# A change to a kernel

A Trainium2 kernel in raw Bass. Each change is traced through the code before it is run; then its result is given, and at the end why.

## The inputs

From the reference program:

~~~python
D_MODEL = 1024
BATCH = 1
SEQ = 256
DEPTH = 1
D_MIX = D_MODEL
D_CONV = D_MIX // 2
CONV_GROUPS = 8
D_GLA = D_MIX - D_CONV
GLA_HEADS = 4
HEAD_V = D_GLA // GLA_HEADS
HEAD_K = HEAD_V // 2
D_GLA_K = GLA_HEADS * HEAD_K
GATE_RANK = 16
GATE_NORMALIZER = 16.0
CHUNK = 64
D_FF = 2816
CONV_WIDTH = 3
EPS = 1e-6
SPLIT_SIZES = (D_CONV, D_CONV, D_CONV,
               D_GLA_K, D_GLA_K, D_GLA, D_GLA,
               GATE_RANK, GATE_RANK)
D_IN = sum(SPLIT_SIZES)
QBLK = 128
P_DIM = 256
MLA_HEADS = 8
Q_LORA = 256
KV_LORA = 128
NOPE_D = 64
ROPE_D = 32
V_D = 64
ROPE_THETA = 10000.0
ML_HEADS = 4
ML_HD = 128
ML_W = ML_HEADS * ML_HD
CONV_K = 4
MIX_W = MLA_HEADS * V_D + ML_W
IN_W = Q_LORA + KV_LORA + ROPE_D + ML_W + ML_W + ML_HEADS + ML_HEADS
N_GROUPS = 4
EXPERTS_PER_GROUP = 8
N_EXPERTS = N_GROUPS * EXPERTS_PER_GROUP
TOP_K = 2
D_EXPERT = 256
MOE_BLK = 128
_drawn_inputs = setup_inputs
def setup_inputs(seed=0):
    out = dict(first_inputs(seed))
    for name, value in second_inputs(seed + 1).items():
        if name != "x":
            out[name + "_2"] = value
    return out
def setup_inputs(seed=0):
    import zlib
    import numpy as np
    out = dict(_drawn_inputs(seed))
    spreads = {}
    factors = {'gate_bias_fwd': 2.871,
     'gate_bias_bwd': 2.804,
     'q_norm_g_2': 8.0,
     'kv_norm_g_2': 7.984,
     'conv_b_2': 3.882,
     'b_igate_2': 64.0,
     'mh_norm_g_2': 13.791,
     'ml_skip_2': 24.863,
     'b_router_group_2': 64.0,
     'b_router_expert_2': 42.057,
     'norm_ple_g_2': 64.0,
     'norm_ffn_g_2': 6.189}
    for name, (base, spread) in spreads.items():
        noise = np.random.default_rng([zlib.crc32(name.encode()), seed]).standard_normal(out[name].shape)
        drawn = base * np.exp(spread * noise) if base else spread * noise
        out[name] = jnp.asarray(drawn.astype(out[name].dtype))
    for name, factor in factors.items():
        out[name] = (out[name] * factor).astype(out[name].dtype)
    return out
~~~

## The kernel

This version passes the check below. Parts that the changes do not touch are left out, as marked.

~~~python
from contextlib import ExitStack
import numpy as np
import concourse.bass as bass
from concourse import mybir
F32 = mybir.dt.float32
F32R = mybir.dt.float32r
BF16 = mybir.dt.bfloat16
I32 = mybir.dt.int32
ALU = mybir.AluOpType
ACT = mybir.ActivationFunctionType
AX = mybir.AxisListType.X
P = 128
SEQ = 256
TB = SEQ // P
D = 1024
KD = D // P
# ... lines 17 to 19 left out
CH = 64
# ... lines 21 to 35 left out
COLS = 4
CAP = P // COLS
# ... lines 38 to 42 left out
UNIT = 4096
SLOTS = 6
# ... lines 45 to 47 left out
ROWS = (("norm_mix_pre", 8), ("norm_ffn_pre", 8), ("conv_a", 12), ("gate_bias_fwd", 2), ("gate_bias_bwd", 2),
        ("gla_head_norm", 1), ("norm_mix_g_2", 8), ("q_norm_g_2", 2), ("kv_norm_g_2", 1), ("conv_w_2", 16),
        ("conv_b_2", 4), ("mh_norm_g_2", 4), ("ml_skip_2", 4), ("norm_ffn_g_2", 8), ("norm_ple_g_2", 8))
def build(nc, a, out):
    with ExitStack() as ctx:
# ... lines 53 to 72 stand in the diff
            "dve_route": (("hmn_ready", 8), ("ym_ready", 2), ("rt_clear", 2), ("pT_ready", 1), ("gsub_ready", 1),
                          ("msub_ready", 1), ("sel_ready", 1)),
        }
        shared = {}
        for group, steps in STEPS.items():
            base = 0
# ... lines 79 to 81 left out
        def at(name, n):
            return n + shared[name][1] if name in shared else n
        def sig(name):
            name = shared[name][0] if name in shared else name
            if name not in sems:
                sems[name] = ctx.enter_context(nc.semaphore(name))
            return sems[name]
        def sb(name, shape, dt=F32):
# ... lines 90 to 100 stand in the diff
        ones = sb("ones", [P, P])
        zb = sb("zb", [P, 512], BF16)
        mask2 = sb("mask2", [P, 2, P])
        epsc = sb("epsc", [P, 1])
        prow = sb("prow", [P, P])
        par = sb("par", [P, P])
        stat = sb("stat", [P, 64])
        small = sb("small", [P, 48])
        cw = sb("cw", [P, 132])[:]
        arena_at = -(-nc.sbuf_base // 32) * 32
        NAR = 19072 - (arena_at // 4 + 19072) % 8
        arena = sb("arena", [P, NAR])
# ... lines 113 to 121 stand in the diff
            col[name] = NROW
            NROW += n
        off = [0]
# ... lines 125 to 129 left out
        def v3(t, a_):
            return t.rearrange("p (a b) -> p a b", a=a_)
        def v4(t, a_, b_):
            return t.rearrange("p (a b c) -> p a b c", a=a_, b=b_)
        yT = hT
        gbT = v3(take(1024), 4)
        mT = v3(take(4 * 258), 4)
        gcT = v3(take(1024), 4)
        cv = gcT
# ... lines 139 to 141 left out
        sgo = v3(take(1024), 4)
        zz = v3(take(1024), 2)
        t1 = v3(take(1024), 2)
        la = v3(take(1024), 2)
# ... lines 146 to 151 stand in the diff
        on = tmp
        tmpP = v4(take(512), 2, 2)
        S_st = v4(take(6 * 256), 6, 2)
        tot = v3(take(16), 2)
        dec = v3(take(16), 2)
        wlr = v3(take(48 * KD), KD)
# ... lines 158 to 165 stand in the diff
        wr = v3(take(288), KD)
        brt = take(36)
# ... lines 168 to 185 left out
        off[0] = FRONT
# ... lines 187 to 197 left out
        off[0] = KEEP
# ... lines 199 to 207 left out
        off[0] = KEEP + UNIT
# ... lines 209 to 213 left out
        off[0] = KEEP + 2 * UNIT
# ... lines 215 to 219 left out
        off[0] = FRONT
# ... lines 221 to 236 left out
        off[0] = ROUTE
# ... lines 238 to 279 left out
        def par_c(name, i, n=1):
            c = col[name] + i
            return par[:, c:c + n]
        w_in = a["w_in"][0].rearrange("(k p) n -> p k n", p=P)
        w_out = a["w_out"][0].rearrange("(k p) n -> p k n", p=P)
        w_up = a["w_up"][0].rearrange("(k p) n -> p k n", p=P)
# ... lines 286 to 292 stand in the diff
        wA = W[:, 5 * UNIT:6 * UNIT][:, 0:KD * 416].rearrange("p (k n) -> p k n", k=KD)
        PAN = [W[:, s * UNIT:(s + 1) * UNIT].rearrange("p (k n) -> p k n", k=KD) for s in range(SLOTS)]
        uq = W[:, 2 * UNIT:2 * UNIT + 1536].rearrange("p (k n) -> p k n", k=2)
        ukv = W[:, 2 * UNIT + 1536:2 * UNIT + 2560]
        wm = W[:, 3 * UNIT:3 * UNIT + 1536].rearrange("p (m h e) -> p m h e", m=3, h=M_HEADS)
# ... lines 298 to 308 stand in the diff
        @block.sync
        def _(sp):
            for b in range(TB):
                sp.dma_start(x_tok[:, b, :], a["x"][0, b * P:(b + 1) * P, :]).then_inc(sig("x_landed"), 16)
            sp.dma_start(wlr, a["w_lr"]).then_inc(sig("wlr_landed"), 16)
# ... lines 314 to 342 stand in the diff
                             (wr[:, :, 0:N_GRP], a["w_router_group_2"][0].rearrange("(k p) n -> p k n", p=P)),
                             (wr[:, :, N_GRP:36], a["w_router_expert_2"][0].rearrange("(k p) n -> p k n", p=P)),
                             (brt[:, 0:N_GRP], a["b_router_group_2"][0:1, :].broadcast_to([P, N_GRP])),
                             (brt[:, N_GRP:36], a["b_router_expert_2"][0:1, :].broadcast_to([P, N_EXP])),
# ... lines 347 to 350 left out
                sp.dma_start(dst, src).then_inc(sig("small_landed"), 16)
# ... lines 352 to 400 left out
        def _(pool):
# ... lines 402 to 418 left out
            pool.affine_select(out=mask2[:, :, 0:CH], in_=mask2[:, :, 0:CH], compare_op=ALU.is_ge, fill=0.0,
                               base=CH - 1, pattern=[[0, 2], [0, CH]], channel_multiplier=-1).then_inc(sig("mask_cut"), 1)
            pool.affine_select(out=mask2[:, :, CH:P], in_=mask2[:, :, CH:P], compare_op=ALU.is_ge, fill=0.0,
                               base=-CH, pattern=[[0, 2], [0, CH]], channel_multiplier=1).then_inc(sig("mask_cut"), 1)
# ... lines 423 to 467 left out
        def _(act):
            def link(ins, count=[0]):
                count[0] += 1
                ins.then_inc(sig("act_chain"), 1)
# ... lines 472 to 478 stand in the diff
                        act.wait_ge(sig("x_landed"), 32)
                    else:
                        act.wait_ge(sig("x_ready"), 2 * (r - 1) + b + 1)
                    link(act.activation(junk[:], x_tok[:, b, :], ACT.Square, scale=D ** -0.5,
# ... lines 483 to 485 left out
                    act.activation(stat[:, 4 * r + 2 + b:4 * r + 3 + b], stat[:, 4 * r + b:4 * r + b + 1], ACT.Sqrt,
                                   bias=epsc[:]).then_inc(sig("std_ready"), 1)
            def post_norm(r):
                for b in range(TB):
                    act.wait_ge(sig("y_done"), 2 * r + b + 1)
                    c = 40 + 4 * r + b
                    link(act.activation(junk[:], ps[:, 4 + 2 * b:6 + 2 * b, :], ACT.Square, scale=D ** -0.5,
                                        accum_out=stat[:, c:c + 1]))
                    act.activation(stat[:, c + 2:c + 3], stat[:, c:c + 1], ACT.Sqrt,
                                   bias=epsc[:]).then_inc(sig("ystd_ready"), 1)
# ... lines 496 to 503 stand in the diff
            link(act.activation(t1, zz, ACT.Abs))
            link(act.activation(t1, t1, ACT.Exp, scale=-1.0))
# ... lines 506 to 511 stand in the diff
            act.wait_ge(sig("cum_ready"), at("cum_ready", 1))
            act.activation(E1, cum, ACT.Exp, scale=1.0 / 16).then_inc(sig("exp_ready"), 1)
            act.activation(E2, cum, ACT.Exp, scale=-1.0 / 16).then_inc(sig("exp_ready"), 1)
# ... lines 515 to 536 stand in the diff
            norm(1)
            for j in range(4):
                b, h = divmod(j, 2)
                act.wait_ge(sig("hT_ready"), 4 + j + 1)
                o = (slice(None), slice(4 * h, 4 * h + 4), slice(b * P, b * P + P))
                act.copy(hT_hl[0][o], hT[o]).then_inc(sig("hT_high"), 1)
            def split_up(p, q, h):
                act.wait_ge(sig(f"up_landed{q}"), h * 32 + 32)
                for c in range(4):
                    if not (isinstance(p, int) and p == 0):
                        act.wait_ge(sig("up_used"), p * 4 + c - 3)
                    act.copy(w_up_hl[0][:, c], U[q][:, :, c // 2, (c % 2) * P:(c % 2 + 1) * P]).then_inc(sig("up_high"), 1)
            def conv_mlp(p, q, h, more=True):
# ... lines 550 to 555 left out
                for g, c in ((0, cgt[q]), (1, cvt[q])):
                    for i in range(2):
                        w = cwp[q][:, 6 * g + 3 * i + 1:6 * g + 3 * i + 2]
                        act.activation(c[:, i, :], ps[:, 2 * q + g, 256 * i:256 * i + 256], ACT.Copy,
                                       scale=w).then_inc(sig("centre_done"), 1)
                act.wait_ge(sig(f"down_landed{q}"), h * 16 + 16)
                for i in range(2):
                    if not (isinstance(p, int) and p == 0):
                        act.wait_ge(sig("down_used"), p * 2 + i)
                    act.copy(w_dn_hl[0][:, i], DN[q][:, i]).then_inc(sig("down_high"), 1)
                act.wait_ge(sig("tap_done"), p * 8 + 9)
                act.activation(gact[q], cgt[q], ACT.Silu).then_inc(sig("gact_ready"), 1)
                act.wait_ge(sig("uact_ready"), p + 2)
                act.copy(uact_hl[0][:, q], uact[q]).then_inc(sig("uact_high"), 1)
# ... lines 570 to 676 left out
            for b in range(TB):
# ... lines 678 to 683 left out
                for half in range(2):
                    act.wait_ge(sig("xo_ready"), 2 * b + half + 1)
                    o = (slice(None), b, slice(512 * half, 512 * half + 512))
                    act.activation(junk[:, 512 * half:512 * half + 512], x_tok[o], ACT.Square, scale=D ** -0.5,
                                   accum_out=small[:, 34 + 2 * b + half:35 + 2 * b + half]).then_inc(sig("xsq_ready"), 1)
                act.wait_ge(sig("ms_ready"), b + 1)
                act.activation(stat[:, 22 + b:23 + b], small[:, 38 + b:39 + b], ACT.Sqrt,
                               bias=epsc[:]).then_inc(sig("fstd_ready"), 1)
        @block.vector
        def _(dve):
            def link(ins, count=[0]):
                count[0] += 1
                ins.then_inc(sig("dve_chain"), 1)
                dve.wait_ge(sig("dve_chain"), count[0])
# ... lines 698 to 703 left out
            def norm(r, gain):
# ... lines 705 to 710 left out
                for j in range(4):
                    b, h = divmod(j, 2)
                    dve.wait_ge(sig("hT_done"), 4 * r + j + 1)
                    dve.tensor_tensor(hT[:, 4 * h:4 * h + 4, b * P:(b + 1) * P],
                                      ps[:, h, :].rearrange("p (k t) -> p k t", k=4),
                                      par_c(gain, 4 * h, 4).unsqueeze(2).broadcast_to([P, 4, P]),
                                      ALU.mult).then_inc(sig("hT_ready"), 1)
            def post_norm(r):
                dve.wait_ge(sig("gbc_landed"), 16 * (r + 1))
                for b in range(TB):
                    c = 42 + 4 * r + b
                    dve.wait_ge(sig("ystd_ready"), 2 * r + b + 1)
                    link(dve.reciprocal(stat[:, c:c + 1], stat[:, c:c + 1]))
                    link(dve.scalar_tensor_tensor(hn[:, b, :], ps[:, 4 + 2 * b:6 + 2 * b, :].rearrange("p a b -> p (a b)"),
# ... lines 725 to 730 stand in the diff
                                  par_c(name, 0, 2).unsqueeze(2).broadcast_to([P, 2, SEQ]), ALU.add).then_inc(sig("z_ready"), 1)
            dve.wait_ge(sig("z_ready"), at("z_ready", 2))
            dve.wait_ge(sig("ln_ready"), at("ln_ready", 1))
            link(dve.scalar_tensor_tensor(la, zz, 0.0, t1, ALU.min, ALU.subtract))
# ... lines 735 to 740 left out
            dve.tensor_tensor(v3(tmp[:, 0, :], 8), totf[:, 0:8].unsqueeze(2).broadcast_to([P, 8, CH]),
                              v3(cum[:, 0, :], 8), ALU.subtract).then_inc(sig("rest_half"), 1)
            link(dve.tensor_tensor(tmp[:, 1, :], cum[:, 1, :], la[:, 1, :], ALU.subtract))
            dve.tensor_tensor(v3(cum[:, 1, :], 8), totf[:, 8:16].unsqueeze(2).broadcast_to([P, 8, CH]),
# ... lines 745 to 787 stand in the diff
                for d in range(2):
                    bank, o = KV_AT[d][k]
                    kv = v3(ps[:, bank, o:o + 256], 2)
                    if k == 0:
                        ins = dve.tensor_copy(S_st[:, 3 * d], kv)
                        link(ins)
                        continue
                    c = (k, 3 - k)[d]
                    for j in range(2):
# ... lines 797 to 815 stand in the diff
                b, h = divmod(j, 2)
                o = (slice(None), slice(4 * h, 4 * h + 4), slice(b * P, b * P + P))
                dve.wait_ge(sig("hT_high"), j + 1)
                dve.tensor_tensor(hT_hl[1][o], hT[o], hT_hl[0][o].bitcast(F32), ALU.subtract).then_inc(sig("hT_low"), 1)
            def split_up(p, q):
                for c in range(4):
                    dve.wait_ge(sig("up_high"), p * 4 + c + 1)
                    dve.tensor_tensor(w_up_hl[1][:, c], U[q][:, :, c // 2, (c % 2) * P:(c % 2 + 1) * P],
                                      w_up_hl[0][:, c].bitcast(F32), ALU.subtract).then_inc(sig("up_low"), 1)
            def conv_mlp(p, q, h, more=True):
# ... lines 826 to 843 left out
                for i in range(2):
                    dve.wait_ge(sig("down_high"), p * 2 + i + 1)
                    dve.tensor_tensor(w_dn_hl[1][:, i], DN[q][:, i], w_dn_hl[0][:, i].bitcast(F32),
                                      ALU.subtract).then_inc(sig("down_low"), 1)
# ... lines 848 to 854 left out
            dve.sem_inc(sig("tap_done"), 1)
            dve.sem_inc(sig("uact_ready"), 1)
# ... lines 857 to 1085 left out
            def dve_step(n, g, r):
# ... lines 1087 to 1091 left out
                scale = stat[:, 14:16].unsqueeze(2).broadcast_to([P, 2, COLS * CAP])
# ... lines 1093 to 1108 left out
            for g in range(NGRP8):
                if g == NGRP8 - 1:
                    for q in range(4):
                        b, half = divmod(q, 2)
# ... lines 1113 to 1124 left out
            for b in range(TB):
                dve.wait_ge(sig("std_ready"), 2 * 4 + b + 1)
                dve.reciprocal(stat[:, 18 + b:19 + b], stat[:, 18 + b:19 + b]).then_inc(sig("rple_ready"), 1)
            dve.wait_ge(sig("pw_ready"), 4)
            for b in range(TB):
                for half in range(2):
                    dve.wait_ge(sig("sgate_ready"), 2 * b + half + 1)
# ... lines 1132 to 1137 left out
                dve.wait_ge(sig("gbc_landed"), 48)
# ... lines 1139 to 1144 left out
        def _(pe):
# ... lines 1146 to 1152 left out
            def norm(r):
                for j in range(4):
                    b, h = divmod(j, 2)
                    pe.wait_ge(sig("hn_ready"), 2 * r + b + 1)
                    if j >= 2:
                        pe.wait_ge(sig("hT_ready"), 4 * r + j - 1)
                    for k in range(4):
# ... lines 1160 to 1172 stand in the diff
            pe.wait_ge(sig("wlr_landed"), 16)
# ... lines 1174 to 1180 stand in the diff
            for d in range(2):
                for j in range(2):
                    last = pe.matmul(ps[:, 4 + d, 256 * j:256 * j + 256], gup[32 * d:32 * d + RANK, j * P:(j + 1) * P], lr[32 * d:32 * d + RANK, :],
# ... lines 1184 to 1214 stand in the diff
                        c = 256 * j + b * P
                        last = pe.matmul(ps[:, (5, 6, 7, 2)[g], 256 * j + P * d:256 * j + P * d + P],
                                         k_in[r:r + 64, d, c:c + P], q_in[r:r + 64, d, c:c + P], start=True, stop=True)
                last.then_inc(sig("scores_done"), 1)
            pe.wait_ge(sig("qk_ready"), at("qk_ready", 6))
            for b in range(TB):
                for d in range(2):
                    for j in range(2):
# ... lines 1223 to 1230 stand in the diff
                    b, r = c // 2, 64 * (c % 2)
                    bank, o = KV_AT[d][k]
                    for j in range(2):
                        for hh in range(2):
                            last = pe.matmul(ps[64 * hh:64 * hh + 64, bank, o + P * j:o + P * j + P],
                                             kot[r:r + 64, b, d, j, 64 * hh:64 * hh + 64],
# ... lines 1237 to 1250 stand in the diff
                        k = (c - 1, 2 - c)[d]
                        if k < 0:
                            continue
                        for h in range(HEADS):
                            j, hh = divmod(h, 2)
                            o = 256 * b + P * j
                            last = pe.matmul(ps[r:r + 64, 6 + hh, o:o + P],
                                             q_in[64 * hh:64 * hh + 64, d, 256 * j + c * CH:256 * j + (c + 1) * CH],
# ... lines 1259 to 1291 stand in the diff
                for c in range(4):
                    pe.wait_ge(sig("up_low"), p * 4 + c + 1)
                    o = ps[:, 2 * q + c // 2, 256 * (c % 2):256 * (c % 2) + 256]
                    for k in range(KD):
# ... lines 1296 to 1306 left out
            pe.sem_inc(sig("down_used"), 1)
# ... lines 1308 to 1316 left out
            for b in range(TB):
# ... lines 1318 to 1321 left out
                last.then_inc(sig("y_done"), 1)
            pe.wait_ge(sig("y_done"), 4)
            pe.sem_inc(sig("mlp_done"), 2)
# ... lines 1325 to 1660 left out
~~~

## The check

Each version is built for the chip and then run in the instruction-level simulator with its race detector on. The run must end, and the outputs must be finite and agree with the reference within bounds. A version can fail by a data race, a semaphore race, a deadlock, NaN or inf, wrong values, a read of memory that it has not written, or a refusal by the build. The simulator fills memory that was never written with NaN and refuses most reads of bytes that still belong to an earlier tile.

## Change 1, to the kernel above

~~~diff
--- before.py
+++ after.py
@@ -53,20 +53,20 @@
         sems = {}
         STEPS = {
             "pe_mix1": (("lr_done", 1), ("q_done", 1), ("pre_done", 2), ("k_done", 1), ("v_done", 2), ("gc_done", 2),
-                        ("gv_done", 2), ("gb_done", 2), ("go_done", 2), ("scores_done", 4), ("kot_done", 2),
-                        ("kv_done", 3), ("o_done", 2), ("onT_done", 2)),
+                        ("scores_done", 4), ("kot_done", 2), ("gv_done", 2), ("kv_done", 3), ("gb_done", 2),
+                        ("o_done", 2), ("go_done", 2), ("onT_done", 2)),
             "pe_mix2": (("icol_done", 1), ("c_done", 2), ("if_done", 1), ("kr_done", 1), ("xm_done", 2), ("cT_done", 2),
                         ("z2_done", 2), ("qa_done", 4), ("ka_done", 4), ("v2_done", 2), ("gT_done", 1), ("negM_done", 2),
                         ("mq_done", 2), ("mk_done", 2), ("mv_done", 2)),
             "pe_route": (("hmT_done", 2), ("y2_done", 2), ("logits_done", 1), ("pT_done", 1), ("rank_done", 1)),
             "act_mix1": (("lr_ready", 1), ("q_ready", 1), ("ln_ready", 1), ("k_ready", 1), ("v_ready", 2),
-                         ("exp_ready", 4), ("gc_ready", 2), ("gb_ready", 2), ("sgo_ready", 2), ("kot_ready", 2),
-                         ("osq_ready", 1), ("ostd_ready", 1)),
+                         ("exp_ready", 4), ("gc_ready", 2), ("kot_ready", 2), ("gb_ready", 2),
+                         ("osq_ready", 1), ("ostd_ready", 1), ("sgo_ready", 2)),
             "act_mix2": (("cstd_ready", 1), ("gln_ready", 1), ("cs_ready", 2), ("xm_ready", 2), ("sz_ready", 2),
                          ("xc_ready", 4), ("qn_ready", 4), ("kn_ready", 4), ("v2_ready", 2), ("floor_ready", 1),
                          ("mq_ready", 2), ("mk_ready", 2), ("mv_ready", 2), ("wexp_ready", 4)),
-            "dve_mix1": (("z_ready", 2), ("rest_half", 1), ("cum_ready", 1), ("qk_ready", 6), ("m_ready", 2),
-                         ("conv_a", 9), ("ya_ready", 1), ("PT_ready", 4), ("oms_ready", 1), ("on_ready", 2),
+            "dve_mix1": (("z_ready", 2), ("rest_half", 1), ("cum_ready", 1), ("qk_ready", 6), ("PT_ready", 4),
+                         ("m_ready", 2), ("conv_a", 9), ("ya_ready", 1), ("oms_ready", 1), ("on_ready", 2),
                          ("yb_ready", 2)),
             "dve_mix2": (("icol_ready", 1), ("cn_ready", 4), ("gz_ready", 2), ("cT_ready", 2), ("gates_ready", 1),
                          ("conv2_done", 4), ("kr_ready", 1), ("qr_ready", 4), ("ucol_ready", 1)),
@@ -90,11 +90,13 @@
             return ctx.enter_context(nc.sbuf_tensor(name, shape, dt))
         ps = ctx.enter_context(nc.psum_tensor("ps", [P, 8, 512], F32))
         x_tok = sb("x_tok", [P, TB, D])
+        hh_at = -(-nc.sbuf_base // 32) * 32
         hh = sb("hh", [P, 2 * TB * D])
         hn = hh[:, 0:TB * D].rearrange("p (b d) -> p b d", b=TB)
         hT = hh[:, TB * D:2 * TB * D].rearrange("p (k t) -> p k t", k=KD)
-        W_at = nc.sbuf_base
+        W_at = -(-nc.sbuf_base // 32) * 32
         W = sb("W", [P, SLOTS * UNIT])
+        junk_at = -(-nc.sbuf_base // 32) * 32
         junk = sb("junk", [P, D])
         gbc = sb("gbc", [P, D])
         ident = sb("ident", [P, P])
@@ -113,9 +115,8 @@
         def split_pair(name, base, word, n):
             return [nc.alloc_sbuf_tensor_at(f"{name}_{part}", [P, n], F32R, offset=base + 4 * (word + k * n)).ap()
                     for k, part in enumerate(("high", "low"))]
-        def slot(n):
-            s = (n % SLOTS) * UNIT
-            return W[:, s:s + UNIT]
+        def rounded(name, base, word, n):
+            return nc.alloc_sbuf_tensor_at(name, [P, n], F32R, offset=base + 4 * word).ap()
         col = {}
         NROW = 0
         for name, n in ROWS:
@@ -146,6 +147,8 @@
         cum = v3(take(1024), 2)
         E1, E2 = t1, zz
         tmp = v3(take(1024), 2)
+        off[0] += -off[0] % 8
+        Q_IN = off[0]
         q_in = v3(take(1024), 2)
         k_in = v3(take(1024), 2)
         k_out = v3(take(1024), 2)
@@ -158,8 +161,11 @@
         lr = take(256)
         gup = take(256)
         rmask = take(512)
-        kot = hn[:, 0, :].rearrange("p (b d j c) -> p b d j c", b=2, d=2, j=2)
-        PT = hn[:, 1, :].rearrange("p (b h i) -> p b h i", b=2, h=4)
+        kot = cum.rearrange("p d t -> p (d t)").rearrange("p (b d j c) -> p b d j c", b=2, d=2, j=2)
+        PT = la.rearrange("p d t -> p (d t)").rearrange("p (b h i) -> p b h i", b=2, h=4)
+        osq = E2
+        h1 = [v3(rounded("h1_high", junk_at, 0, 2 * D), KD), v3(rounded("h1_low", hh_at, 0, 2 * D), KD)]
+        y1 = [v3(rounded("y1_high", arena_at, Q_IN, 2 * D), KD), v3(rounded("y1_low", hh_at, 2 * D, 2 * D), KD)]
         off[0] = 0
         iot = take(SEQ)
         ustrict = take(P)
@@ -286,7 +292,11 @@
         w_down = a["w_down"][0].rearrange("(k p) n -> p k n", p=P)
         dense = [(w_in[:, :, c:c + 512], 512) for c in (C_Q, C_V, C_GC, C_GV, C_GB, C_GO)]
         dense += [(w_out[:, :, c:c + 512], 512) for c in (0, 512)]
-        N_D1 = len(dense)
+        RAW = (2, 3, 0, 5)
+        HIGH = (1, 4)
+        PANEL_DONE = (("k_done", 1), ("v_done", 2), ("gc_done", 2), ("gv_done", 2), ("gb_done", 2), ("go_done", 2), ("y_done", 2))
+        dense_low = [rounded(f"dense_low{s}", W_at, s * UNIT, UNIT) for s in RAW]
+        dense_high = [rounded(f"dense_high{s}", W_at, s * UNIT, UNIT) for s in HIGH]
         w_in2 = a["w_in_2"][0].rearrange("(k p) n -> p k n", p=P)
         w_o = a["w_o_2"][0].rearrange("(k p) n -> p k n", p=P)
         w_pg = a["w_ple_gate_2"][0].rearrange("(k p) n -> p k n", p=P)
@@ -298,11 +308,16 @@
         w_moe = a["w_moe"]
         wple = ring(PLE_AT)[:, 0:2048].rearrange("p (k n) -> p k n", k=2)
         wpg = [ring(NCHUNK + 1 + h).rearrange("p (k n) -> p k n", k=KD) for h in range(2)]
-        def panel(n, width=512):
-            return slot(n)[:, 0:KD * width].rearrange("p (k n) -> p k n", k=KD)
+        def panel(n):
+            s = RAW[n % 4] * UNIT
+            return W[:, s:s + UNIT].rearrange("p (k n) -> p k n", k=KD)
+        def panel_hl(n):
+            return [t.rearrange("p (k n) -> p k n", k=KD) for t in (dense_high[n % 2], dense_low[n % 4])]
+        def piece(t, n, c):
+            return t[:, 2 * c:2 * c + 2, :] if n in (1, 6, 7) else t[:, :, c * P:(c + 1) * P]
         U = [W[:, s * UNIT:(s + 1) * UNIT].rearrange("p (k g n) -> p k g n", k=KD, g=2) for s in (2, 3)]
         DN = [W[:, 4 * UNIT + s * 2048:4 * UNIT + (s + 1) * 2048].rearrange("p (i n) -> p i n", i=2) for s in (0, 1)]
-        KV_AT = (((3, 0), (1, 0), (3, 256)), ((0, 0), (4, 0), (0, 256)))
+        KV_AT = (((5, 0), (1, 0), (5, 256)), ((0, 0), (6, 0), (0, 256)))
         def o_ps(b):
             return ps[:, 6:8, 256 * b:256 * b + 256].rearrange("p h (j c) -> p h j c", j=2)
         block = ctx.enter_context(nc.Block())
@@ -314,29 +329,30 @@
             for n, (src, width) in enumerate(dense):
                 if n == 1:
                     sp.wait_ge(sig("frow_landed"), 16)
-                if n >= SLOTS:
-                    sp.wait_ge(sig("panel_used"), n - SLOTS + 1)
-                sp.dma_start(panel(n, width), src).then_inc(sig(f"landed{n % SLOTS}"), 16)
+                if n >= 4:
+                    sp.wait_ge(sig(PANEL_DONE[n - 4][0]), at(*PANEL_DONE[n - 4]))
+                sp.dma_start(panel(n), src).then_inc(sig(f"landed{n % 4}"), 16)
                 if n == 0:
                     for i, name in enumerate(("gate_up_fwd", "gate_up_bwd")):
                         sp.dma_start(gup[32 * i:32 * i + RANK, :], a[name][0]).then_inc(sig("gup_landed"), 16)
-            sp.wait_ge(sig("panel_used"), 5)
             def load_up(i, s):
                 for g in range(2):
                     sp.dma_start(U[s][:, :, g, :],
                                  w_up[:, :, bass.ds(i * 256 + g * D_FF, 256)]).then_inc(sig(f"up_landed{s}"), 16)
             def load_down(i, s):
                 sp.dma_start(DN[s], w_down[:, bass.ds(i * 2, 2), :]).then_inc(sig(f"down_landed{s}"), 16)
+            sp.wait_ge(sig("gb_done"), at("gb_done", 2))
             load_up(0, 0)
+            sp.wait_ge(sig("go_done"), at("go_done", 2))
+            load_up(1, 1)
+            sp.wait_ge(sig("y_done"), 2)
             load_down(0, 0)
-            load_up(1, 1)
             load_down(1, 1)
             def reload(i, q):
                 sp.wait_ge(sig("up_low"), i * 8 + 4 * q + 4)
                 load_up(i * 2 + q + 2, q)
                 sp.wait_ge(sig("down_low"), i * 4 + 2 * q + 2)
                 load_down(i * 2 + q + 2, q)
-            sp.wait_ge(sig("panel_used"), N_D1)
             sp.dma_start(wA, w_in2[:, :, 0:416]).then_inc(sig("a2_landed"), 16)
             sp.wait_ge(sig("x_ready"), 2)
             for dst, src in ((wif, w_in2[:, :, C2_I:C2_I + 8]),
@@ -472,7 +488,6 @@
                 act.wait_ge(sig("act_chain"), count[0])
             act.dma_start(prow[0:NROW, :], a["rows"]).then_inc(sig("rows_landed"), 16)
             act.dma_start(frow3, a["conv_ffn"][0].rearrange("t (r c) -> r t c", c=P)).then_inc(sig("frow_landed"), 16)
-            act.dma_start(gbc[:], a["norm_mix_post"][0:1, :].broadcast_to([P, D])).then_inc(sig("gbc_landed"), 16)
             def norm(r, halves=range(TB)):
                 for b in halves:
                     if r == 0:
@@ -496,8 +511,21 @@
             act.wait_ge(sig("cleared"), 8)
             act.activation(small[:, 47:48], epsc[:], ACT.Sqrt).then_inc(sig("table_ready"), 1)
             norm(0)
+            for j in range(4):
+                b, h = divmod(j, 2)
+                act.wait_ge(sig("hT_ready"), j + 1)
+                o = (slice(None), slice(4 * h, 4 * h + 4), slice(b * P, b * P + P))
+                act.copy(h1[0][o], hT[o]).then_inc(sig("h1_high"), 1)
+            def round_panel(n, chunks=range(4)):
+                act.wait_ge(sig(f"landed{n % 4}"), 16 * (n // 4 + 1))
+                if n >= 2:
+                    act.wait_ge(sig(PANEL_DONE[n - 2][0]), at(*PANEL_DONE[n - 2]))
+                for c in chunks:
+                    act.copy(piece(panel_hl(n)[0], n, c), piece(panel(n), n, c)).then_inc(sig("dense_high"), 1)
+            round_panel(0)
             act.wait_ge(sig("lr_done"), at("lr_done", 1))
             act.copy(lr[0:48], ps[0:48, 2, 0:SEQ]).then_inc(sig("lr_ready"), 1)
+            round_panel(1)
             act.wait_ge(sig("q_done"), at("q_done", 1))
             act.mul(qT, ps[:, 3, :], 0.125).then_inc(sig("q_ready"), 1)
             act.wait_ge(sig("z_ready"), at("z_ready", 2))
@@ -506,6 +534,7 @@
             act.activation(t1, t1, ACT.Ln, bias=1.0).then_inc(sig("ln_ready"), 1)
             act.wait_ge(sig("k_done"), at("k_done", 1))
             act.copy(kT, ps[:, 6, :]).then_inc(sig("k_ready"), 1)
+            round_panel(2)
             for b in range(TB):
                 act.wait_ge(sig("v_done"), at("v_done", b + 1))
                 act.copy(v_tok[:, b, :], ps[:, (7, 2)[b], :]).then_inc(sig("v_ready"), 1)
@@ -515,22 +544,36 @@
             act.activation(dec, tot, ACT.Exp, scale=1.0 / 16).then_inc(sig("exp_ready"), 1)
             act.wait_ge(sig("rest_ready"), 1)
             act.activation(tmp, tmp, ACT.Exp, scale=1.0 / 16).then_inc(sig("exp_ready"), 1)
+            round_panel(3)
             for h in range(2):
                 act.wait_ge(sig("gc_done"), at("gc_done", h + 1))
                 act.copy(gcT[:, 2 * h:2 * h + 2, :], ps[:, 3 + h, :]).then_inc(sig("gc_ready"), 1)
+            round_panel(4)
+            for b in range(TB):
+                act.wait_ge(sig("kot_done"), at("kot_done", b + 1))
+                act.copy(kot[:, b], ps[:, b, :]).then_inc(sig("kot_ready"), 1)
+            round_panel(5)
             for h in range(2):
                 act.wait_ge(sig("gb_done"), at("gb_done", h + 1))
-                act.copy(gbT[:, 2 * h:2 * h + 2, :], ps[:, (7, 2)[h], :]).then_inc(sig("gb_ready"), 1)
+                act.copy(gbT[:, 2 * h:2 * h + 2, :], ps[:, 2 + h, :]).then_inc(sig("gb_ready"), 1)
+            round_panel(6, (0, 1))
+            act.wait_ge(sig("o_done"), at("o_done", 2))
+            act.activation(osq, ps[:, 6:8, :], ACT.Square).then_inc(sig("osq_ready"), 1)
+            act.wait_ge(sig("ya_ready"), at("ya_ready", 1))
+            act.copy(y1[0][:, 0:4, :], yT[:, 0:4, :]).then_inc(sig("y1_high"), 1)
+            act.wait_ge(sig("oms_ready"), at("oms_ready", 1))
+            act.activation(stat[:, 28:36], stat[:, 20:28], ACT.Sqrt, scale=1.0 / P, bias=epsc[:]).then_inc(sig("ostd_ready"), 1)
+            round_panel(6, (2, 3))
             for h in range(2):
                 act.wait_ge(sig("go_done"), at("go_done", h + 1))
-                act.activation(sgo[:, 2 * h:2 * h + 2, :], ps[:, 3 + h, :], ACT.Silu).then_inc(sig("sgo_ready"), 1)
-            for b in range(TB):
-                act.wait_ge(sig("kot_done"), at("kot_done", b + 1))
-                act.copy(kot[:, b], ps[:, b, :]).then_inc(sig("kot_ready"), 1)
-            act.wait_ge(sig("o_done"), at("o_done", 2))
-            act.activation(v3(junk[:], 2), ps[:, 6:8, :], ACT.Square).then_inc(sig("osq_ready"), 1)
-            act.wait_ge(sig("oms_ready"), at("oms_ready", 1))
-            act.activation(stat[:, 28:36], stat[:, 20:28], ACT.Sqrt, scale=1.0 / P, bias=epsc[:]).then_inc(sig("ostd_ready"), 1)
+                act.activation(sgo[:, 2 * h:2 * h + 2, :], ps[:, 4 + h, :], ACT.Silu).then_inc(sig("sgo_ready"), 1)
+            act.dma_start(gbc[:], a["norm_mix_post"][0:1, :].broadcast_to([P, D])).then_inc(sig("gbc_landed"), 16)
+            round_panel(7, (0, 1))
+            for b in range(TB):
+                act.wait_ge(sig("yb_ready"), at("yb_ready", b + 1))
+                o = (slice(None), slice(4, 8), slice(b * P, b * P + P))
+                act.copy(y1[0][o], yT[o]).then_inc(sig("y1_high"), 1)
+            round_panel(7, (2, 3))
             post_norm(0)
             act.wait_ge(sig("x_ready"), 2)
             act.dma_start(gbc[:], a["norm_ffn_post"][0:1, :].broadcast_to([P, D])).then_inc(sig("gbc_landed"), 16)
@@ -725,6 +768,18 @@
                                                   stat[:, c:c + 1], gbc[:], ALU.mult, ALU.mult))
                     dve.tensor_tensor(x_tok[:, b, :], x_tok[:, b, :], hn[:, b, :], ALU.add).then_inc(sig("x_ready"), 1)
             norm(0, "norm_mix_pre")
+            for j in range(4):
+                b, h = divmod(j, 2)
+                o = (slice(None), slice(4 * h, 4 * h + 4), slice(b * P, b * P + P))
+                dve.wait_ge(sig("h1_high"), j + 1)
+                dve.tensor_tensor(h1[1][o], hT[o], h1[0][o].bitcast(F32), ALU.subtract).then_inc(sig("h1_low"), 1)
+            def remainder(n, chunks=range(4)):
+                for c in chunks:
+                    dve.wait_ge(sig("dense_high"), 4 * n + c + 1)
+                    dve.tensor_tensor(piece(panel_hl(n)[1], n, c), piece(panel(n), n, c),
+                                      piece(panel_hl(n)[0], n, c).bitcast(F32), ALU.subtract).then_inc(sig("dense_low"), 1)
+            remainder(0)
+            remainder(1)
             for d, name in enumerate(("gate_bias_fwd", "gate_bias_bwd")):
                 dve.wait_ge(sig("pre_done"), at("pre_done", d + 1))
                 dve.tensor_tensor(v3(zz[:, d, :], 2), v3(ps[:, 4 + d, :], 2),
@@ -745,43 +800,30 @@
                               v3(tmp[:, 1, :], 8), ALU.subtract).then_inc(sig("cum_ready"), 1)
             dve.wait_ge(sig("rest_half"), at("rest_half", 1))
             dve.sem_inc(sig("rest_ready"), 1)
+            remainder(2)
             dve.wait_ge(sig("q_ready"), at("q_ready", 1))
             dve.wait_ge(sig("k_ready"), at("k_ready", 1))
             for s, (dst, src, e) in enumerate(((q_in, qT, E1), (k_in, kT, E2), (k_out, kT, tmp))):
                 dve.wait_ge(sig("exp_ready"), at("exp_ready", (1, 2, 4)[s]))
                 for d in range(2):
                     dve.tensor_tensor(dst[:, d, :], src, e[:, d, :], ALU.mult).then_inc(sig("qk_ready"), 1)
+            remainder(3)
+            dve.wait_ge(sig("mask_cut"), 4)
+            for g in range(4):
+                b, hh_ = divmod(g, 2)
+                dve.wait_ge(sig("scores_done"), at("scores_done", g + 1))
+                link(dve.tensor_tensor(tmpP, v4(ps[:, (5, 6, 7, 2)[g], :], 2, 2),
+                                       mask2[:].unsqueeze(1).broadcast_to([P, 2, 2, P]), ALU.mult))
+                dve.tensor_tensor(PT[:, b, hh_:4:2, :], tmpP[:, :, 0, :], tmpP[:, :, 1, :],
+                                  ALU.add).then_inc(sig("PT_ready"), 1)
+                dve.wait_ge(sig("PT_ready"), at("PT_ready", g + 1))
+            remainder(4)
             for h in range(2):
                 dve.wait_ge(sig("gc_ready"), at("gc_ready", h + 1))
                 dve.wait_ge(sig("gv_done"), at("gv_done", h + 1))
-                dve.tensor_tensor(mT[:, 2 * h:2 * h + 2, 1:257], v3(ps[:, 5 + h, :], 2), gcT[:, 2 * h:2 * h + 2, :],
+                dve.tensor_tensor(mT[:, 2 * h:2 * h + 2, 1:257], v3(ps[:, 3 + h, :], 2), gcT[:, 2 * h:2 * h + 2, :],
                                   ALU.mult).then_inc(sig("m_ready"), 1)
             dve.wait_ge(sig("m_ready"), at("m_ready", 2))
-            for tap in range(3):
-                for t in range(4):
-                    w = par_c("conv_a", 4 * tap + t)
-                    src = mT[:, t, tap:tap + 256]
-                    if tap == 0:
-                        ins = dve.tensor_scalar(cv[:, t, :], src, w, None, ALU.mult)
-                    else:
-                        ins = dve.scalar_tensor_tensor(cv[:, t, :], src, w, cv[:, t, :], ALU.mult, ALU.add)
-                    if t == 3:
-                        link(ins)
-                    else:
-                        ins.then_inc(sig("conv_a"), 1)
-                dve.wait_ge(sig("conv_a"), at("conv_a", 3 * (tap + 1)))
-            dve.wait_ge(sig("gb_ready"), at("gb_ready", 2))
-            dve.wait_ge(sig("go_done"), at("go_done", 2))
-            dve.tensor_tensor(yT[:, 0:4, :], cv, gbT, ALU.mult).then_inc(sig("ya_ready"), 1)
-            dve.wait_ge(sig("mask_cut"), 4)
-            for g in range(4):
-                b, hh = divmod(g, 2)
-                dve.wait_ge(sig("scores_done"), at("scores_done", g + 1))
-                link(dve.tensor_tensor(tmpP, v4(ps[:, (5, 6, 7, 2)[g], :], 2, 2),
-                                       mask2[:].unsqueeze(1).broadcast_to([P, 2, 2, P]), ALU.mult))
-                dve.tensor_tensor(PT[:, b, hh:4:2, :], tmpP[:, :, 0, :], tmpP[:, :, 1, :],
-                                  ALU.add).then_inc(sig("PT_ready"), 1)
-                dve.wait_ge(sig("PT_ready"), at("PT_ready", g + 1))
             dec4 = dec.rearrange("p d (j c) -> p d j c", j=2)
             for k in range(3):
                 dve.wait_ge(sig("kv_done"), at("kv_done", 3))
@@ -797,19 +839,45 @@
                         link(dve.scalar_tensor_tensor(S_st[:, 3 * d + k, j, :], S_st[:, 3 * d + k - 1, j, :],
                                                       dec4[:, d, j, c:c + 1], kv[:, j, :], ALU.mult, ALU.add))
                 dve.sem_inc(sig("S_ready"), 1)
+            for tap in range(3):
+                for t in range(4):
+                    w = par_c("conv_a", 4 * tap + t)
+                    src = mT[:, t, tap:tap + 256]
+                    if tap == 0:
+                        ins = dve.tensor_scalar(cv[:, t, :], src, w, None, ALU.mult)
+                    else:
+                        ins = dve.scalar_tensor_tensor(cv[:, t, :], src, w, cv[:, t, :], ALU.mult, ALU.add)
+                    if t == 3:
+                        link(ins)
+                    else:
+                        ins.then_inc(sig("conv_a"), 1)
+                dve.wait_ge(sig("conv_a"), at("conv_a", 3 * (tap + 1)))
+            remainder(5)
+            dve.wait_ge(sig("gb_ready"), at("gb_ready", 2))
+            dve.tensor_tensor(yT[:, 0:4, :], cv, gbT, ALU.mult).then_inc(sig("ya_ready"), 1)
+            remainder(6, (0, 1))
             dve.wait_ge(sig("osq_ready"), at("osq_ready", 1))
-            dve.tensor_reduce(stat[:, 20:28], v3(junk[:], 8), AX, ALU.add).then_inc(sig("oms_ready"), 1)
+            dve.tensor_reduce(stat[:, 20:28], v3(osq.rearrange("p a t -> p (a t)"), 8), AX, ALU.add).then_inc(sig("oms_ready"), 1)
+            dve.wait_ge(sig("y1_high"), 1)
+            dve.tensor_tensor(y1[1][:, 0:4, :], yT[:, 0:4, :], y1[0][:, 0:4, :].bitcast(F32), ALU.subtract).then_inc(sig("y1_low"), 1)
             dve.wait_ge(sig("ostd_ready"), at("ostd_ready", 1))
             link(dve.reciprocal(stat[:, 28:36], stat[:, 28:36]))
             for b in range(TB):
                 dve.tensor_tensor(on[:, b, :].rearrange("p (j h c) -> p h j c", j=2, h=2), o_ps(b),
                                   v4(stat[:, 28:36], 2, 2)[:, :, b, :].unsqueeze(3).broadcast_to([P, 2, 2, P]),
                                   ALU.mult).then_inc(sig("on_ready"), 1)
+            remainder(6, (2, 3))
             dve.wait_ge(sig("sgo_ready"), at("sgo_ready", 2))
             for b in range(TB):
                 dve.wait_ge(sig("onT_done"), at("onT_done", b + 1))
                 dve.scalar_tensor_tensor(yT[:, 4:8, b * P:(b + 1) * P], v3(ps[:, b, :], 4), par_c("gla_head_norm", 0),
                                          sgo[:, :, b * P:(b + 1) * P], ALU.mult, ALU.mult).then_inc(sig("yb_ready"), 1)
+            remainder(7, (0, 1))
+            for b in range(TB):
+                o = (slice(None), slice(4, 8), slice(b * P, b * P + P))
+                dve.wait_ge(sig("y1_high"), b + 2)
+                dve.tensor_tensor(y1[1][o], yT[o], y1[0][o].bitcast(F32), ALU.subtract).then_inc(sig("y1_low"), 1)
+            remainder(7, (2, 3))
             post_norm(0)
             norm(1, "norm_ffn_pre")
             for j in range(4):
@@ -1160,13 +1228,17 @@
                         last = pe.transpose(ps[:, h, k * P:(k + 1) * P], hn[:, b, (4 * h + k) * P:(4 * h + k + 1) * P], ident[:])
                     last.then_inc(sig("hT_done"), 1)
                 pe.wait_ge(sig("hT_ready"), 4 * r + 4)
-            def landed(n):
-                pe.wait_ge(sig(f"landed{n % SLOTS}"), 16 * (n // SLOTS + 1))
-            def project_T(n, tile, bank, signal, used=False):
+            def product(o, lhs, rhs, first, last_k):
+                pe.matmul(o, lhs[0], rhs[0], start=first, stop=False, skip_group_check=True)
+                pe.matmul(o, lhs[0], rhs[1], start=False, stop=False, skip_group_check=True)
+                return pe.matmul(o, lhs[1], rhs[0], start=False, stop=last_k, skip_group_check=True)
+            def project_T(n, tile, bank, signal):
                 for i in range(2):
+                    pe.wait_ge(sig("dense_low"), 4 * n + tile + i + 1)
+                    o = slice((tile + i) * P, (tile + i + 1) * P)
                     for k in range(KD):
-                        last = pe.matmul(ps[:, bank, 256 * i:256 * i + 256], panel(n)[:, k, (tile + i) * P:(tile + i + 1) * P],
-                                         hT[:, k, :], start=(k == 0), stop=(k == KD - 1))
+                        last = product(ps[:, bank, 256 * i:256 * i + 256], [t[:, k, o] for t in panel_hl(n)],
+                                       [t[:, k, :] for t in h1], k == 0, k == KD - 1)
                 last.then_inc(sig(signal), 1)
             norm(0)
             pe.wait_ge(sig("params_out"), 3)
@@ -1174,7 +1246,7 @@
             for k in range(KD):
                 last = pe.matmul(ps[0:48, 2, 0:SEQ], wlr[:, k, :], hT[:, k, :], start=(k == 0), stop=(k == KD - 1))
             last.then_inc(sig("lr_done"), 1)
-            landed(0)
+            pe.wait_ge(sig("h1_low"), 4)
             project_T(0, 0, 3, "q_done")
             pe.wait_ge(sig("gup_landed"), 32)
             pe.wait_ge(sig("lr_ready"), at("lr_ready", 1))
@@ -1184,31 +1256,23 @@
                                      start=True, stop=True)
                 last.then_inc(sig("pre_done"), 1)
             project_T(0, 2, 6, "k_done")
-            pe.wait_ge(sig("k_done"), at("k_done", 1))
-            pe.sem_inc(sig("panel_used"), 1)
-            landed(1)
             for b in range(TB):
                 for k in range(KD):
-                    last = pe.matmul(ps[:, (7, 2)[b], :], hT[:, k, b * P:(b + 1) * P], panel(1)[:, k, :],
-                                     start=(k == 0), stop=(k == KD - 1))
+                    pe.wait_ge(sig("dense_low"), 4 + k // 2 + 1)
+                    last = product(ps[:, (7, 2)[b], :], [t[:, k, b * P:(b + 1) * P] for t in h1],
+                                   [t[:, k, :] for t in panel_hl(1)], k == 0, k == KD - 1)
                 last.then_inc(sig("v_done"), 1)
-            pe.wait_ge(sig("v_done"), at("v_done", 2))
-            pe.sem_inc(sig("panel_used"), 1)
-            for n, banks, name, free in ((2, (3, 4), "gc", (("q_ready", 1), ("z_ready", 1))),
-                                         (3, (5, 6), "gv", (("z_ready", 2), ("k_ready", 1))),
-                                         (4, (7, 2), "gb", (("v_ready", 1), ("v_ready", 2))),
-                                         (5, (3, 4), "go", (("gc_ready", 1), ("gc_ready", 2)))):
-                landed(n)
+            def project(n, name, banks, free):
                 for h in range(2):
                     pe.wait_ge(sig(free[h][0]), at(*free[h]))
                     project_T(n, 2 * h, banks[h], name + "_done")
-                pe.wait_ge(sig(name + "_done"), at(name + "_done", 2))
-                pe.sem_inc(sig("panel_used"), 1)
+            project(2, "gc", (3, 4), (("q_ready", 1), ("z_ready", 1)))
+            pe.wait_ge(sig("z_ready"), at("z_ready", 2))
             for g in range(4):
                 b, hh = divmod(g, 2)
                 r = 64 * hh
                 pe.wait_ge(sig("qk_ready"), at("qk_ready", 4))
-                free = (("m_ready", 1), ("m_ready", 2), ("gb_ready", 1), ("gb_ready", 2))[g]
+                free = (("k_ready", 1), ("k_ready", 1), ("v_ready", 1), ("v_ready", 2))[g]
                 pe.wait_ge(sig(free[0]), at(*free))
                 for j in range(2):
                     for d in range(2):
@@ -1223,8 +1287,9 @@
                         o = (2 * d + j) * P
                         last = pe.transpose(ps[:, b, o:o + P], k_out[:, d, 256 * j + b * P:256 * j + b * P + P], ident[:])
                 last.then_inc(sig("kot_done"), 1)
-            pe.wait_ge(sig("sgo_ready"), at("sgo_ready", 2))
+            project(3, "gv", (3, 4), (("gc_ready", 1), ("gc_ready", 2)))
             pe.wait_ge(sig("kot_ready"), at("kot_ready", 2))
+            pe.wait_ge(sig("PT_ready"), at("PT_ready", 2))
             for k in range(3):
                 for d in range(2):
                     c = (k, 3 - k)[d]
@@ -1237,14 +1302,14 @@
                                              v_tok[r:r + 64, b, (2 * j + hh) * P:(2 * j + hh + 1) * P], start=True, stop=True)
                 last.then_inc(sig("kv_done"), 1)
             pe.wait_ge(sig("PT_ready"), at("PT_ready", 4))
+            project(4, "gb", (2, 3), (("PT_ready", 4), ("m_ready", 1)))
+            pe.wait_ge(sig("S_ready"), 3)
             for b in range(TB):
                 for h in range(HEADS):
                     j, hh = divmod(h, 2)
                     o = 256 * b + P * j
                     pe.matmul(ps[:, 6 + hh, o:o + P], PT[:, b, h, :], v_tok[:, b, h * P:(h + 1) * P],
                               start=(j == 0), stop=False, skip_group_check=True)
-                if b == 0:
-                    pe.wait_ge(sig("S_ready"), 3)
                 for c in (2 * b, 2 * b + 1):
                     r = 64 * (c % 2)
                     for d in range(2):
@@ -1259,33 +1324,32 @@
                                              S_st[64 * hh:64 * hh + 64, 3 * d + k, j, :],
                                              start=False, stop=True, skip_group_check=True)
                 last.then_inc(sig("o_done"), 1)
-            for b in range(TB):
-                pe.wait_ge(sig("kot_ready"), at("kot_ready", b + 1))
+            project(5, "go", (4, 5), (("m_ready", 2), ("m_ready", 2)))
+            for b in range(TB):
                 pe.wait_ge(sig("on_ready"), at("on_ready", b + 1))
                 for h in range(HEADS):
                     last = pe.transpose(ps[:, b, h * P:(h + 1) * P], on[:, b, h * P:(h + 1) * P], ident[:])
                 last.then_inc(sig("onT_done"), 1)
-            def project_tok(n0, signal):
+            pe.wait_ge(sig("y1_low"), 1)
+            pe.wait_ge(sig("sgo_ready"), at("sgo_ready", 2))
+            for half in range(2):
                 for b in range(TB):
-                    for h in range(2):
-                        landed(n0 + h)
-                        for k in range(KD):
-                            last = pe.matmul(ps[:, 4 + 2 * b + h, :], yT[:, k, b * P:(b + 1) * P], panel(n0 + h)[:, k, :],
-                                             start=(k == 0), stop=(k == KD - 1))
-                    last.then_inc(sig(signal), 1)
-            pe.wait_ge(sig("ya_ready"), at("ya_ready", 1))
-            pe.wait_ge(sig("yb_ready"), at("yb_ready", 2))
-            project_tok(6, "y_done")
-            pe.wait_ge(sig("y_done"), 2)
-            pe.sem_inc(sig("panel_used"), 2)
+                    for k in range(4):
+                        pe.wait_ge(sig("dense_low"), 4 * (6 + half) + k // 2 + 1)
+                        product(ps[:, 4 + 2 * b + half, :], [t[:, k, b * P:(b + 1) * P] for t in y1],
+                                [t[:, k, :] for t in panel_hl(6 + half)], k == 0, False)
+            for b in range(TB):
+                pe.wait_ge(sig("y1_low"), b + 2)
+                for half in range(2):
+                    for k in range(4, KD):
+                        pe.wait_ge(sig("dense_low"), 4 * (6 + half) + k // 2 + 1)
+                        last = product(ps[:, 4 + 2 * b + half, :], [t[:, k, b * P:(b + 1) * P] for t in y1],
+                                       [t[:, k, :] for t in panel_hl(6 + half)], False, k == KD - 1)
+                last.then_inc(sig("y_done"), 1)
             norm(1)
             pe.wait_ge(sig("x_ready"), 2)
             for n in range(4):
                 pe.matmul(ps[:, 4 + n, :], zb[:, 0:P], zb[:], start=True, stop=False, skip_group_check=True)
-            def product(o, lhs, rhs, first, last_k):
-                pe.matmul(o, lhs[0], rhs[0], start=first, stop=False, skip_group_check=True)
-                pe.matmul(o, lhs[0], rhs[1], start=False, stop=False, skip_group_check=True)
-                return pe.matmul(o, lhs[1], rhs[0], start=False, stop=last_k, skip_group_check=True)
             def up(p, q):
                 if not (isinstance(p, int) and p == 0):
                     pe.wait_ge(sig("tap_done"), p * 8 - 7)
~~~

### Trace

1. Inventory, in diff order.
 - `STEPS`: reorders the shared groups pe_mix1, act_mix1, dve_mix1.
 - Allocation: `hh_at`, `W_at`, `junk_at` rounded up to 32; `slot` gives way to `rounded` (F32R aliases).
 - Arena: `off[0]` padded to 8 words, `Q_IN` kept.
 - Views: `kot` moves to `cum`, `PT` to `la`, `osq` is `E2`; `h1` lies on junk+gbc and hh words 0..2047; `y1` on q_in+k_in and hh 2048..4095.
 - Panels: `RAW=(2,3,0,5)`, `HIGH=(1,4)`, `PANEL_DONE`, `panel_hl`, `piece`; `KV_AT` banks 5,1 / 0,6.
 - SP: `panel_used` becomes PANEL_DONE waits; up and down loads reordered.
 - ACT: h1 copies, `round_panel`, kot before gb, sgo last, gbc DMA late.
 - DVE: h1 remainders, `remainder`, PT before m, S before conv, y1 remainders.
 - PE: `product`, `project`, new bank order, output projection split by k halves.

2. Do increments follow the new STEPS order? PE emits lr, q, pre×2, k, v×2, gc×2, scores×4, kot×2, gv×2, kv×3, gb×2, o×2, go×2, onT×2: the table exactly. ACT emits lr, q, ln, k, v×2, exp×4, gc×2, kot×2, gb×2, osq, ostd, sgo×2: exact. DVE emits z×2, rest_half, cum, qk×6, PT×4, m×2, conv_a×9, ya, oms, on×2, yb×2: exact. Each group has one incrementing engine in program order.

3. h1 aliases. h1_high is 2048 words from `junk_at`: junk 4096 bytes, then gbc. `norm(0)` writes junk on ACT through `link`, which waits on its own chain. The first h1 copy comes later on ACT. The gbc DMA overwrites the upper half; ACT issues it after `go_done` 2, and go is the last reader of h1. Ordered.
 h1_low covers hn. Its j=0 write touches words 512..639, which the j=1 transposes read. DVE's `norm` has already waited for `hT_done` 4 over all j, so every transpose is finished.

4. Panel slots. Panels 0..3 go to slots 2,3,0,5; 4..7 repeat them. Load 4 waits k_done (panel 0), 5 v_done 2, 6 gc_done 2, 7 gv_done 2: each is the slot's last reader. Highs alternate 1,4; `round_panel(n)` waits PANEL_DONE[n-2], for example panel 7 waits go_done 2 (panel 5, slot 4). The low overwrites raw in place: DVE waits `dense_high` 4n+c+1, so ACT's read of that piece is complete, and the piece indices match. `landed0` reaches 32 only through a load issued after k_done, so its first 16 are already consumed; one DMA in flight per semaphore, as the Trainium skill's DMA page asks.

5. Later users of W. `load_up(0,0)` goes to slot 2 after gb_done (panel 4). `load_up(1,1)` goes to slot 3 after go_done (panel 5). DN in slot 4 and wA in slot 5 follow `y_done` 2, when panel 7's high and low are spent. Closed.

6. PSUM banks, PE write against earlier readers.
 - lr bank 2, q 3, pre 4,5, k 6, v 7,2. The v write to 2 follows `lr_ready`.
 - gc 3,4: q_ready, z_ready 1.
 - scores 5,6,7,2: z_ready 2, k_ready, v_ready 1, v_ready 2.
 - kot 0,1: hT_ready earlier. gv 3,4: gc_ready 1,2.
 - kv 5,1,0,6: kot_ready 2 covers 0,1; PT_ready 2 covers 5,6.
 - gb 2,3: PT_ready 4, m_ready 1 (DVE reads `3 + h`).
 - o 6,7: S_ready 3 and PT_ready 4.
 - go 4,5: m_ready 2, and S_ready 3 already waited.
 - onT 0,1: S_ready. Output 4,5: sgo_ready 2; 6,7: on_ready 2, which itself follows osq through oms and ostd.
 No bank is written while another engine still reads it.

7. Accumulation bits. The Trainium skill's PSUM page says a start clears bits over the whole bank in the written quadrants. In `project_T` i=0 finishes its group before i=1 starts. In the output projection each of four banks gets start only at k==0, and later halves use False. Interleaving is across banks, so no sum is lost. For o, b=1's start clears bits of finished b=0 columns, keeping their data.

8. y1. `y1_high` first half replaces q_in; ACT has waited `o_done` 2, the last q_in reader. The second half replaces k_in, done at scores. `y1_low` is yT itself: `y1[1] = yT - y1[0]` in place, elementwise on equal indices. Is ACT's read of yT over? DVE waits `y1_high` 1 and then b+2 (2, 3); ACT's waits on ya/yb also order DVE's own write before its read. Is hT still read when ya is written? The lr matmul precedes pre_done, which DVE waited; projections now read h1, so the removed go_done wait has no remaining purpose.

9. kot in cum: ACT reads cum for E1 and E2, and writes kot only after its `kot_done` wait, which follows PE's wait for qk_ready 6 and DVE's for exp_ready, so those reads are complete; DVE's last printed cum use precedes cum_ready. PE reads kot after kot_ready 2. PT in la: the printed la reads are DVE's own, through `link`, whose wait completes them ahead of PT; lines 735 to 740 are left out.

10. Deadlock, followed in order.
 - DVE remainder(0) needs ACT's round 0 (landed0 only); remainder(1) needs round 1 after lr_done, which needs no panel.
 - PE q needs dense_low 2, k 4, v 8: all before z. Pre then releases z, ln, cum.
 - ACT round 2 follows k_done; DVE remainder(2) follows cum and rest_ready, so ACT's cum wait is free.
 - PE gc needs 12. ACT round 3 needs v_done. DVE qk then remainder(3) gives 16. Scores need qk 4, and PT needs scores.
 - ACT round 4 needs gc_done and load 4; kot_ready follows. gv needs 16 and gc_ready. kv needs kot_ready and PT 2.
 - DVE remainder(4) gives 20, m needs gv; gb needs 20 and m_ready 1. S needs kv_done 3, present before gb.
 - ACT round 5 needs gv_done; remainder(5) gives 24 for go. ya needs gb_ready.
 - ACT round 6 (0,1) needs gb_done; then o_done, ya, oms. DVE gives 25, 26, then oms once osq arrives, then waits y1_high 1, which ACT issues before its oms wait.
 - go releases sgo and round 7 (0,1); onT needs on_ready; yb needs both.
 - PE half 1 waits dense_low 29, 30, given after yb, which waits on nothing later than onT. Then y1_low 2, 3 and 31, 32 come in DVE order.
 No cycle.

11. Operands and names. Matmul pairs are both F32R, written by ACT copy or DVE as F32R, as the MLP splits already do. DVE reads high with `.bitcast(F32)`. `hh_` avoids nothing harmful: PE's `hh` is local. `product` is now defined before its uses. In-place sources are fp32 in SBUF with two inputs starting at partition 0, so the vector page's quadrant hang does not apply.

12. Unseen: whether omitted lines still name `slot`, `landed` or `panel_used`, and whether three more semaphores (six new, three gone) fit. No printed line decides either. Arena growth is at most 7 words.

13. Post_norm(0): gbc_landed 16 comes from the late DMA; junk and hn are rewritten only after y_done. Norm(1) writes hT after y_done as well.

14. Weighing: no fault was met on the printed lines. The riskiest access is the gbc DMA over h1_high, closed by `act.wait_ge(sig("go_done"), at("go_done", h + 1))`; next is the in-place low over raw, closed by the dense_high wait. The forecast is a pass, with doubt left for omitted lines.

Verdict before the run: it passes the check (chance of passing: 82 in 100).

### Result

The version passed the check. It also gave the right result on a Trainium2 chip.

## Why change 1 passed

A near version failed with a data race:

~~~text
PsumBankConflict: PSUM bank conflict (core 0): PE WRITE(ps) and the earlier PE WRITE(ps) both use PSUM bank 0, partitions 0-31, and nothing orders them: the earlier instruction is PE instruction #395 and engine PE is only synchronized with PE instructions through #296. PSUM collision: two Tensor Engine matmuls from different row tiles (stationary operands at SBUF partitions 0 and 64, tiling mode 64x64) write the same PSUM bank quadrant (partitions 0-63 and 0-63) without ordering. The PE array runs different row tiles of one tiling mode concurrently; on trn2 this is NRT error 1004 (PSUM_COLLISION) at 4 or more fp32 columns per matmul and silently wrong sums at 1-2 columns.
[cut]
~~~

From that version to this one:

~~~diff
--- before.py
+++ after.py
@@ -318,5 +318,5 @@
         U = [W[:, s * UNIT:(s + 1) * UNIT].rearrange("p (k g n) -> p k g n", k=KD, g=2) for s in (2, 3)]
         DN = [W[:, 4 * UNIT + s * 2048:4 * UNIT + (s + 1) * 2048].rearrange("p (i n) -> p i n", i=2) for s in (0, 1)]
-        KV_AT = (((0, 0), (0, 256), (1, 0)), ((1, 256), (5, 0), (5, 256)))
+        KV_AT = (((5, 0), (1, 0), (5, 256)), ((0, 0), (6, 0), (0, 256)))
         def o_ps(b):
             return ps[:, 6:8, 256 * b:256 * b + 256].rearrange("p h (j c) -> p h j c", j=2)
@@ -1290,5 +1290,5 @@
             project(3, "gv", (3, 4), (("gc_ready", 1), ("gc_ready", 2)))
             pe.wait_ge(sig("kot_ready"), at("kot_ready", 2))
-            pe.wait_ge(sig("PT_ready"), at("PT_ready", 1))
+            pe.wait_ge(sig("PT_ready"), at("PT_ready", 2))
             for k in range(3):
                 for d in range(2):
~~~

The placement of the kv products could most easily have broken. Their rows are `r = 64 * (c % 2)` with `c = (k, 3 - k)[d]`, so over k the row start runs 0, 64, 0 for d=0 and 64, 0, 64 for d=1. `KV_AT = (((5, 0), (1, 0), (5, 256)), ((0, 0), (6, 0), (0, 256)))` gives banks 5 and 6 only row tile 0, and banks 1 and 0 only row tile 64.

The near version used `((0, 0), (0, 256), (1, 0))` for d=0, so row tiles 0 and 64 both wrote bank 0. That fits the message: bank 0, stationary operands at partitions 0 and 64, mode 64x64. The pair is likely d=0, k=0 and k=1. Its banks 1 and 5 were mixed in the same way (not run separately).

Bank 6 held the second scores group, on rows 64, before kv writes it from rows 0. `pe.wait_ge(sig("PT_ready"), at("PT_ready", 2))` orders kv's write after DVE's read of that group; a wait for 1 would cover only DVE's read of the first group, in bank 5.

The rule stands in the message and in the Trainium skill's PSUM page: different row tiles must not write one bank at the same time. The kernel before the change also gave each bank only one row tile of the kv products.

The trace in hindsight. Step 6 came nearest to deciding the case: its "PT_ready 2 covers 5,6" names the right wait, but the step tests only "PE write against earlier readers". No step computes the row tile of each kv product, so unordered PE writes into one bank, the near version's fault, were never examined, and "No bank is written while another engine still reads it" does not exclude them. The pass was reached without closing that risk. Step 9 left lines 735 to 740 open, and step 12 left open whether omitted lines still use removed names and whether the semaphores fit. The pass settles these for this build.

To carry over. When a change moves PSUM placements of matmuls with 64-row operands, tabulate each product's operand start partition against its bank, and, for writes of one tiling mode to the same PSUM bank quadrant, require one row tile or a wait or an explicit drain that orders the PE writes, besides checking other engines' reads.
